# A change to a kernel

A Trainium2 kernel in raw Bass. Each change is traced through the code before it is run; then its result is given, and at the end why.

## The inputs

From the reference program:

~~~python
D_MODEL = 1024
BATCH = 1
SEQ = 512
DEPTH = 1
DEC_BATCH = 8
DEC_SEQ = 4
PAST_LEN = 1024
PAGE_SIZE = 128
D_CONV = D_MODEL // 2
CONV_W = 31
N_HEADS = 16
HEAD_DIM = D_MODEL // N_HEADS
N_KV_HEADS = 4
KV_GROUP = N_HEADS // N_KV_HEADS
IDX_HEADS = 8
IDX_DIM = 64
TOPK_MAX = 256
Q_BLOCK = 128
ROPE_THETA = 500000.0
ROPE_FRAC = 4
PEER_HEADS = 8
PEER_NKEYS = 128
PEER_N_EXPERTS = PEER_NKEYS * PEER_NKEYS
PEER_DQ = 128
PEER_TOPK = 16
PEER_BLOCK = 128
ALPHA = (2.0 * DEPTH) ** 0.25
BETA = (8.0 * DEPTH) ** -0.25
LN_EPS = 1e-5
kernel_name = 'gated_conformer_dsa_peer_decoder_step'
_gather_rows = jax.vmap(lambda a, i: jnp.take(a, i, axis=0))
_drawn_inputs = setup_inputs
def setup_inputs(seed: int = 0) -> dict:
    key = jax.random.key(seed)
    ks = jax.random.split(key, 24)
    n_pages = PAST_LEN // PAGE_SIZE
    n_used = DEC_BATCH * n_pages
    n_pool = n_used + max(1, n_used // 4)
    nrm = lambda k, shape: jax.random.normal(k, shape, dtype=jnp.float32)
    sizes, _ = _proj_layout()
    col_scale = jnp.concatenate([jnp.full((s,), sc, dtype=jnp.float32) for s, sc in
                                 zip(sizes, (1.0, 1.0, 1.0, BETA, 1.0, 1.0, 1.0, 1.0, 1.0))])
    page_table = jax.random.permutation(ks[0], n_pool)[:n_used].reshape(DEC_BATCH, n_pages).astype(jnp.int32)
    return {
        'x_prompt': nrm(ks[1], (BATCH, SEQ, D_MODEL)),
        'x_sample': nrm(ks[2], (DEC_BATCH, DEC_SEQ, D_MODEL)),
        'cache_k': nrm(ks[3], (n_pool, PAGE_SIZE, N_KV_HEADS, HEAD_DIM)),
        'cache_v': nrm(ks[4], (n_pool, PAGE_SIZE, N_KV_HEADS, HEAD_DIM)) * BETA,
        'cache_kidx': nrm(ks[5], (n_pool, PAGE_SIZE, IDX_DIM)),
        'state_conv': nrm(ks[6], (DEC_BATCH, CONV_W - 1, D_CONV)) * 0.5,
        'page_table': page_table,
        'w_in': nrm(ks[7], (D_MODEL, sum(sizes))) * D_MODEL ** -0.5 * col_scale,
        'conv_w': nrm(ks[8], (CONV_W, D_CONV)) * CONV_W ** -0.5,
        'conv_b': nrm(ks[9], (D_CONV,)) * 0.01,
        'conv_ln_g': 1.0 + 0.05 * nrm(ks[10], (D_CONV,)),
        'conv_ln_b': 0.01 * nrm(ks[11], (D_CONV,)),
        'w_conv_out': nrm(ks[12], (D_CONV, D_MODEL)) * D_CONV ** -0.5 * BETA,
        'w_out': nrm(ks[13], (D_MODEL, D_MODEL)) * D_MODEL ** -0.5 * BETA,
        'ln1_g': 1.0 + 0.05 * nrm(ks[14], (D_MODEL,)),
        'ln1_b': 0.01 * nrm(ks[15], (D_MODEL,)),
        'peer_w_query': nrm(ks[16], (D_MODEL, PEER_HEADS, PEER_DQ)) * D_MODEL ** -0.5,
        'peer_keys1': nrm(ks[17], (PEER_HEADS, PEER_NKEYS, PEER_DQ // 2)) * (PEER_DQ // 2) ** -0.5,
        'peer_keys2': nrm(ks[18], (PEER_HEADS, PEER_NKEYS, PEER_DQ // 2)) * (PEER_DQ // 2) ** -0.5,
        'peer_u': nrm(ks[19], (PEER_N_EXPERTS, D_MODEL)) * D_MODEL ** -0.5,
        'peer_v': nrm(ks[20], (PEER_N_EXPERTS, D_MODEL)) * BETA,
        'ln2_g': 1.0 + 0.05 * nrm(ks[21], (D_MODEL,)),
        'ln2_b': 0.01 * nrm(ks[22], (D_MODEL,)),
    }
def setup_inputs(seed=0):
    import zlib
    import numpy as np
    out = dict(_drawn_inputs(seed))
    spreads = {}
    factors = {'conv_b': 4.539, 'conv_ln_b': 6.29, 'ln2_b': 5.67}
    for name, (base, spread) in spreads.items():
        noise = np.random.default_rng([zlib.crc32(name.encode()), seed]).standard_normal(out[name].shape)
        drawn = base * np.exp(spread * noise) if base else spread * noise
        out[name] = __import__('jax').numpy.asarray(drawn.astype(out[name].dtype))
    for name, factor in factors.items():
        out[name] = (out[name] * factor).astype(out[name].dtype)
    return out
~~~

## The kernel

This version passes the check below. Parts that the changes do not touch are left out, as marked.

~~~python
from contextlib import ExitStack
import itertools
import numpy as np
import concourse.bass as bass
from concourse import mybir
F32 = mybir.dt.float32
U32 = mybir.dt.uint32
I32 = mybir.dt.int32
ALU = mybir.AluOpType
ACT = mybir.ActivationFunctionType
AX = mybir.AxisListType
P = 128
D_MODEL = 1024
SEQ = 512
N_TILES = SEQ // P
DEC_BATCH, DEC_SEQ = 8, 4
N_SAMPLE = DEC_BATCH * DEC_SEQ
N_TOKENS = SEQ + N_SAMPLE
PAST_LEN, PAGE = 1024, 128
N_PAGES = PAST_LEN // PAGE
N_POOL = 80
D_CONV, CONV_W = 512, 31
N_HEADS, HEAD_DIM, N_KV = 16, 64, 4
KV_GROUP = N_HEADS // N_KV
D_KV = N_KV * HEAD_DIM
IDX_HEADS, IDX_DIM = 8, 64
# ... lines 27 to 30 left out
PEER_HEADS, PEER_NKEYS, PEER_DQ, PEER_TOPK = 8, 128, 128, 16
SLOTS = PEER_HEADS * PEER_TOPK
# ... lines 33 to 35 left out
IDX_SCALE = (IDX_HEADS * IDX_DIM) ** -0.5
KC = D_MODEL // P
CC = D_CONV // P
# ... lines 39 to 41 left out
Z_A, Z_B = 0, D_CONV
Z_Q = Z_B + D_CONV
Z_K = Z_Q + N_HEADS * HEAD_DIM
Z_QI = Z_K + D_KV
Z_KI = Z_QI + IDX_HEADS * IDX_DIM
Z_V = Z_KI + IDX_DIM
Z_WI = Z_V + D_KV
Z_GC = Z_WI + IDX_HEADS
Z_GA = Z_GC + D_MODEL
Z_COLS = Z_GA + D_MODEL
N_ROT = (Z_V - Z_Q) // HEAD_DIM
HEAD_AT = [(2 * (i // 8) + i % 2) * KV_GROUP + i // 2 % KV_GROUP for i in range(N_HEADS)]
BLK = 512
N_BLK = Z_COLS // BLK
BLK_REST = Z_COLS - N_BLK * BLK
PLACES, W_PLACES, END_PLACES = 11, 6, 8
QUAD, N_QUADS, LONE = 32, 4, 2
CONV_PARAMS = CONV_W + 3
QB = 2 * DEC_SEQ
HALF = P // 2
DEC_PAIRS = DEC_BATCH // 2
S_HEADS = PEER_HEADS // 4
# ... lines 64 to 66 left out
def _build(nc, io, ctx):
# ... lines 68 to 70 left out
        def mark(self, ins):
            ins.then_inc(self.sem, 1)
            self.n += 1
            return self.n
        def until(self, n):
            self.eng.wait_ge(self.sem, n)
        def link(self, ins):
            self.until(self.mark(ins))
    def sb(name, cols, parts=P, dt=F32):
        return ctx.enter_context(nc.sbuf_tensor(name, [parts, cols], dt))
    w_conv_out = sb("w_conv_out_s", CC * D_MODEL)
    w_out = sb("w_out_s", KC * D_MODEL)
    w_query = sb("w_query_s", KC * D_MODEL)
    peer_keys = sb("peer_keys_s", PEER_HEADS * PEER_NKEYS)
    ident = sb("ident_s", P)
    conv_p = sb("conv_p", CC * CONV_PARAMS)
    rope = sb("rope_s", 2 * ROPE_DIM)
    zt = sb("zt", Z_COLS)
    small = sb("small", 944)
    z_stages = sb("z_stages", 2 * BLK)
    z_stage_b = z_stages[:, 0:BLK]
    N_PAIRS, IDX_PAIRS, KV_PAIRS = N_HEADS // 2, IDX_HEADS // 2, N_KV // 2
    keep = sb("keep", KV_PAIRS * SEQ + SEQ + N_TILES * D_KV)
    kT = keep[:, 0:1024]
    kiT = keep[:, 1024:1536]
# ... lines 96 to 99 left out
    soft_score = sb("soft_score", 6 * SEQ)
# ... lines 101 to 104 left out
    conv_acc = sb("conv_acc", D_CONV)
    causal = conv_acc
    U_COLS = CC * (P + CONV_W - 1)
    uah = sb("uah", U_COLS + 2 * D_MODEL)
    uT = uah[:, 0:U_COLS]
    actT = uah[:, U_COLS:U_COLS + D_MODEL]
    late = sb("late", D_MODEL + 4 * SLOTS + 8 * SLOTS)
# ... lines 112 to 121 left out
    bank = [ctx.enter_context(nc.psum_tensor(f"bank{i}", [P, BLK], F32)) for i in range(4)]
    acc = ctx.enter_context(nc.psum_tensor("acc", [P, D_MODEL], F32))
    wide = ctx.enter_context(nc.psum_tensor("wide", [P, D_MODEL], F32))
    s_bank = bank[0:2]
    t_bank = bank[2:4]
    zs = nc.dram_tensor("z_rows", (N_TILES + 1, P, Z_COLS), F32, kind="Internal").ap()
    att_s = nc.dram_tensor("att_sample", (DEC_BATCH, HALF, HEAD_DIM), F32, kind="Internal").ap()
# ... lines 129 to 143 left out
    wou = w_out[:, :].rearrange("p (c n) -> p c n", c=KC)
    wqu = w_query[:, :].rearrange("p (c n) -> p c n", c=KC)
    pk = peer_keys[:, :].rearrange("p (h n) -> p h n", h=PEER_HEADS)
    cp = conv_p[:, :].rearrange("p (c n) -> p c n", c=CC)
# ... lines 148 to 182 left out
    zero = small[:, 816:944]
# ... lines 184 to 199 left out
    def sem(name):
        return ctx.enter_context(nc.semaphore(name))
# ... lines 202 to 213 left out
    z_loaded = sem("z_loaded")
# ... lines 215 to 232 left out
    conv_done = sem("conv_done")
# ... lines 234 to 239 left out
    conv_mm = sem("conv_mm")
# ... lines 241 to 287 left out
    page_in = sem("page_in")
    kidx_in = [sem("kidx_in0"), sem("kidx_in1")]
    v_pages_in = [sem("v_pages_in0"), sem("v_pages_in1")]
    vnew_in = sem("vnew_in")
    w_query_back = sem("w_query_back")
    k_in = [sem("k_in0"), sem("k_in1")]
    s_idx_mm = sem("s_idx_mm")
    s_idx_relu = sem("s_idx_relu")
    s_idx_sum = sem("s_idx_sum")
    s_wsel = sem("s_wsel")
# ... lines 298 to 301 left out
    s_qk = sem("s_qk")
    s_max = sem("s_max")
    s_exp = sem("s_exp")
    s_pt = sem("s_pt")
    s_ptc = sem("s_ptc")
# ... lines 307 to 327 stand in the diff
        j_apart = soft_score[rows, at:at + 2 * 96].rearrange("p (j n) -> p j n", j=2)
# ... lines 329 to 344 stand in the diff
    page_s = small[0:1, 192:192 + DEC_BATCH * N_PAGES].bitcast(I32)
    S_T = N_TILES
    block = ctx.enter_context(nc.Block())
    GROUPS = 6
# ... lines 349 to 390 left out
               (0.497, 485.0), (0.51, 488.0), (0.537, 500.0), (0.541, 501.0), (0.549, 504.0), (0.558, 507.0),
               (0.56, 508.0), (0.618, 532.0), (0.63, 537.0), (0.638, 540.0), (0.648, 543.0), (0.65, 544.0),
               (0.69, 561.0), (0.70, 565.0), (0.71, 568.0), (0.982, 665.0), (1.0, 669.0))
    CLOCK_T = ((0.0, 0.0), (0.012, 10.0), (0.02, 12.0), (0.05, 22.0), (0.09, 36.0), (0.2, 75.0), (0.48, 160.0),
# ... lines 395 to 401 stand in the diff
        start = step_at(t - 1) + FRONT_LAG if t >= 2 else 0.0
        for x in pieces:
            yield start + float(np.interp(x, *zip(*clock)))
# ... lines 405 to 427 left out
    def idx_before(t):
        return sum(IDX_HEADS // heads_per_group(k, IDX_HEADS) for k in range(1, t))
# ... lines 430 to 434 left out
    def loads_of(t):
        return 48 * t + 32
    def rows_stored(t):
# ... lines 438 to 444 stand in the diff
    def dots_before(t):
        return t * SLOTS
    def sums_before(v):
# ... lines 448 to 450 left out
    def homes():
        last, landed, age, order = [None] * PLACES, [0] * PLACES, [0] * PLACES, None
        n_free, n_end = 3 * P // 4, [f for _, f in FETCHES].index(("v", LAST, 0))
        for n, (_, f) in enumerate(FETCHES):
# ... lines 455 to 464 left out
    HOMES = dict(homes())
# ... lines 466 to 485 left out
        while any(x.at is not None for x in strands):
# ... lines 487 to 490 left out
        for _ in merge(*pieces):
            pass
    @block.sync
    def _(sp):
# ... lines 495 to 499 left out
        def weight_half(slot, k, lo, hi):
            i, rows = block_of(k)[0], chunk_rows(k)
            src = io["w_in"][i][:, rows, lo:hi] if i < N_BLK else io["w_in_rest"]
# ... lines 503 to 537 left out
        def front(t):
# ... lines 539 to 547 left out
            if t == LAST:
                sp.wait_ge(u_ready, t + 1)
                sp.dma_start(io["conv_prompt"], zt[P - (CONV_W - 1):P, Z_A:Z_A + D_CONV]).then_inc(rows_out, 16)
# ... lines 551 to 554 left out
            sp.dma_start(io["k_prompt"][t], zt[:, Z_K:Z_K + D_KV]).then_inc(rows_out, 16)
            sp.dma_start(io["v_prompt"][t], zt[:, Z_V:Z_V + D_KV]).then_inc(rows_out, 16)
            sp.dma_start(io["kidx_prompt"][t], zt[:, Z_KI:Z_KI + IDX_DIM]).then_inc(rows_out, 16)
            if t == 1:
                yield 0.25
                sp.wait_ge(z_stored_b[0], blocks_stored(N_BLK + 1, 0) - 16)
                sp.dma_start(zt[:, Z_EARLY:], zs[1, :, Z_EARLY:]).then_inc(z_rest_in, 16)
# ... lines 562 to 564 left out
        def finish(t, params, y):
# ... lines 566 to 579 left out
            else:
                for j in range(N_QUADS):
                    rows, m = slice(QUAD * j, QUAD * j + N_SAMPLE // N_QUADS), N_SAMPLE // N_QUADS
                    sp.dma_start(io["y_sample"][m * j:m * (j + 1), :], y[rows, :]).then_inc(y_stored, 16)
# ... lines 584 to 596 stand in the diff
            tile_loads(S_T, n)
# ... lines 598 to 613 stand in the diff
                         io["state_conv"][:, DEC_SEQ:, :]).then_inc(rows_out, 16)
            sp.wait_ge(roped, S_T + 1)
# ... lines 616 to 628 stand in the diff
                for r in range(2):
                    for g in range(N_KV):
                        rows = slice(N_HEADS * g, N_HEADS * (g + 1))
# ... lines 632 to 660 stand in the diff
            for b in range(DEC_BATCH):
                rows = att_s[b].rearrange("(h q) d -> q h d", q=DEC_SEQ)
                dst = zt[b * DEC_SEQ:(b + 1) * DEC_SEQ, Z_Q:Z_Q + D_MODEL].rearrange("q (h d) -> q h d", h=N_HEADS)
                sp.dma_start(dst, rows).then_inc(scratch_in, 16)
            norm_loads(S_T, n, io["x_rows"][S_T, 0:n, :])
        run(first_pass(), second_pass(), *(timed(front(t), t) for t in range(N_TILES)), timed(front_sample(), S_T),
            *(finish(t, ln2_soft, soft[:, 0:D_MODEL]) for t in range(LAST - 1)), finish(LAST - 1, ln2_ring, y_ring))
        n = N_SAMPLE
# ... lines 669 to 684 left out
    def _(pool):
        for dst in (uT, kT, kiT, vrows):
            nc.gpsimd.memset(dst, 0.0).then_inc(s_zero, 1)
        nc.gpsimd.memset(zero, 0.0).then_inc(s_zero, 1)
        for dst, src in ((ident, "ident"), (conv_p, "conv_params")):
            pool.dma_start(dst[:, :], io[src]).then_inc(consts_in, 16)
# ... lines 691 to 693 left out
        def fetch(f, table, numbers):
            place, _, previous = HOMES[f]
# ... lines 696 to 713 left out
        for ready, dst, src in ((6, w_conv_out, "w_conv_out"), (12, w_out, "w_out"), (18, peer_keys, "peer_keys"),
                                (18, w_query, "w_query")):
            pool.wait_ge(w_used, ready)
            pool.dma_start(dst[:, :], io[src]).then_inc(weights_in[src], 16)
        for _, (table, tile, number) in FETCHES:
# ... lines 719 to 731 left out
    def _(act):
        chain = Chain(act, act_chain)
# ... lines 734 to 754 left out
        def store_blocks():
            for g in range(N_TARGETS * (N_BLK + 1)):
                i, j = g // N_TARGETS, g % N_TARGETS
                sample = j == N_TARGETS - 1
                width = width_of(i)
# ... lines 760 to 783 left out
        def copy_group(g, dst, src):
            act.wait_ge(transposed, g + 1)
            nc.scalar.copy(dst, src).then_inc(t_copied, 1)
# ... lines 787 to 849 left out
        def attention(t, lo, hi):
# ... lines 851 to 853 left out
            def exp(g):
                act.wait_ge(maxed, before + g + 1)
                for k in range(per):
                    at, cols = g * per + k, slice(k * seen, (k + 1) * seen)
# ... lines 858 to 910 left out
        def rectified(t):
            seen, per = (t + 1) * P, heads_per_group(t, IDX_HEADS)
            for g in range(IDX_HEADS // per):
                yield AT_IDX + 0.005 * per * g + 0.001
                act.wait_ge(idx_mm, idx_before(t) + g + 1)
                if g >= 2:
                    act.wait_ge(idx_used, (t - 1) * IDX_HEADS + per * (g - 1))
                nc.scalar.activation(sc2[:, g % 2, 0:per * seen], s_bank[g % 2][:, 0:per * seen],
                                     ACT.Relu).then_inc(idx_relu, 1)
        def front_sample():
# ... lines 921 to 934 stand in the diff
            act.wait_ge(transposed, base + 5)
            for c in range(CC):
                last = nc.scalar.copy(smp_uT[:, c, :, CONV_W - 1:],
# ... lines 938 to 961 stand in the diff
                    act.wait_ge(s_qk, p)
                for r in range(2):
                    new = slice((2 * p + r) * DEC_SEQ, (2 * p + r + 1) * DEC_SEQ)
                    for half in range(2):
                        rows = slice(HEAD_DIM * half, HEAD_DIM * (half + 1))
                        last = nc.scalar.copy(query_block(rows, r, half), smp_qall[rows, :, :, new])
                last.then_inc(s_qbd, 1)
            yield AT_S_ATT - 0.02
            queries_of(0)
            for p in range(DEC_PAIRS):
# ... lines 972 to 981 left out
                for j, (src, lo, hi) in enumerate(((t_bank[1], 0, 4), (wide[:, 0:BLK], 4, 8))):
                    yield at + (0.42 + 0.05 * j) * S_ATT_STEP
                    act.wait_ge(s_pt, p * 3 + j + 1)
                    if j == 0 and p:
                        act.wait_ge(s_pv, p)
                    nc.scalar.copy(smp_pt[:, lo:hi, :], src[:, :].rearrange("p (t n) -> p t n", t=4)).then_inc(s_ptc, 1)
                act.wait_ge(s_pt, p * 3 + 3)
# ... lines 989 to 997 stand in the diff
            act.wait_ge(dotted, dots_before(v) + n)
            nc.scalar.activation(gelu_a[:, 0:n], dots[:, 0:n], ACT.Gelu).then_inc(gelued, 1)
        def weights(v):
# ... lines 1001 to 1003 left out
            acc_v = wide if v == S_T else acc
            nc.scalar.copy(wT[:, 0:tokens(v)], acc_v[:, 0:tokens(v)]).then_inc(wT_ready, 1)
# ... lines 1006 to 1039 left out
    def _(pe):
        def first_pass():
            pe.wait_ge(xT_in, 16)
            for h in range(N_HALVES):
                i, half = block_of(h)
                lo, hi = needed(i)
                width, chunks = hi - lo, KC // 2 if h < 2 * N_BLK else KC
# ... lines 1047 to 1058 left out
        def second_pass():
            x = (xT_1, xT_2, xT_3, xT_s)
            for k in range(N_HALVES):
                i, half = block_of(k)
                width, chunks = width_of(i), KC // 2 if k < 2 * N_BLK else KC
# ... lines 1064 to 1088 left out
        def indices_T(u, n):
            pe.wait_ge(routed, heads_routed(u))
            if u == S_T:
                for k in range(N_QUADS):
                    rows = slice(QUAD * k, QUAD * (k + 1))
# ... lines 1094 to 1098 left out
        def transpose_group(dst, parts, n, width):
            for i, part in enumerate(parts):
                last = nc.tensor.transpose(dst[0:width, i * n:(i + 1) * n], part, ident[0:n, 0:n])
            last.then_inc(transposed, 1)
# ... lines 1103 to 1116 left out
        def conv(t, n):
# ... lines 1118 to 1136 left out
            if t == 0:
                pe.wait_ge(weights_in["w_conv_out"], 16)
            yield from product(wide, n, cy3, wco, CC, conv_mm, conv_at(0.51, n), conv_at(0.537, n))
        def tail(t, n):
# ... lines 1141 to 1147 left out
            yield from product(wide, n, aT3, wou, KC, out_mm, tail_at(0.56, n), tail_at(0.618, n))
            yield tail_at(0.638, n)
            pe.wait_ge(h_ready, t + 1)
            halves(h_of[t % 2], n, h_trans)
            yield tail_at(0.648, n)
            pe.wait_ge(h_copied, 2 * t + 2)
            if t == 0:
# ... lines 1155 to 1161 stand in the diff
                        yield tail_at(0.65 + 0.02 * r + 0.0025 * c, n)
                    last = nc.tensor.matmul(s_bank[r][0:n, :], aT3[:, c, 0:n], wqu[:, c, r * BLK:(r + 1) * BLK],
                                            start=(c == 0), stop=(c == KC - 1))
                last.then_inc(pq_mm, 1)
# ... lines 1166 to 1170 left out
            for j in range(2 if t == S_T else 0):
                rows = slice(64 * j, 64 * j + 64)
# ... lines 1173 to 1179 left out
            for j in range(0 if t == S_T else 4):
                rows = slice(64 * (j % 2), 64 * (j % 2) + 64)
# ... lines 1182 to 1210 left out
        def front(t):
            first = groups_before(t)
            pairs = lambda col, k: [zt[:, col + P * i:col + P * (i + 1)] for i in range(k)]
            def index_keys():
                ki = zt[:, Z_KI:Z_KI + IDX_DIM]
# ... lines 1216 to 1252 left out
        def attention(t, at, lo, hi):
# ... lines 1254 to 1279 left out
            for g in range(n_groups):
# ... lines 1281 to 1292 left out
                if t and g == n_groups // 2:
                    pe.wait_ge(conv_done, t + 1)
# ... lines 1295 to 1303 left out
        def front_sample():
            n = N_SAMPLE
            base = groups_before(N_TILES)
            yield 0.02
            indices_T(LAST, P)
# ... lines 1309 to 1319 stand in the diff
            pe.wait_ge(t_copied, base + 3)
            transpose_group(t_bank[0], [zt[0:n, Z_A + P * c:Z_A + P * (c + 1)] for c in range(CC)], n, P)
            yield 0.04
# ... lines 1323 to 1353 stand in the diff
                        yield at + step * i
                    if i == 2 and p:
                        pe.wait_ge(s_ptc, 3 * p)
                    for j in range(3):
                        for r in range(2):
                            b, rows = 2 * p + r, slice(HALF * r, HALF * (r + 1))
# ... lines 1360 to 1366 stand in the diff
                                                    skip_group_check=True)
                last.then_inc(s_qk, 1)
            yield AT_S_ATT - 0.02
            pe.wait_ge(s_bias, 1)
            yield from scores(0, AT_S_ATT - 0.02, 0.005)
            for p in range(DEC_PAIRS):
                at = AT_S_ATT + p * S_ATT_STEP
                yield at + 0.4 * S_ATT_STEP
                pe.wait_ge(s_exp, p + 1)
                for dst, lo in ((t_bank[1], 0), (wide, 4)):
                    for j in range(4):
                        last = nc.tensor.transpose(dst[:, j * P:(j + 1) * P], smp_p[:, (lo + j) * P:(lo + j + 1) * P],
                                                   ident[:, :])
                    last.then_inc(s_pt, 1)
                nc.tensor.transpose(t_bank[0][0:DEC_SEQ, P:2 * P], smp_p[:, PAST_LEN:], ident[:, :]).then_inc(s_pt, 1)
                if p + 1 < DEC_PAIRS:
                    yield at + 0.5 * S_ATT_STEP
# ... lines 1384 to 1391 stand in the diff
                for j in range(N_PAGES + 1):
                    for r in range(2):
                        rows, values = (P, smp_v[r][:, j, :]) if j < N_PAGES else (DEC_SEQ, smp_vnew[:, 2 * p + r, :])
                        last = nc.tensor.matmul(wide[HALF * r:HALF * (r + 1), BLK:BLK + D_KV],
                                                smp_pt[0:rows, j, HALF * r:HALF * (r + 1)], values, start=(j == 0),
                                                stop=(j == N_PAGES), skip_group_check=True)
                last.then_inc(s_pv, 1)
            yield from tail(S_T, n)
        def weights_T(v):
# ... lines 1401 to 1406 left out
            if v == S_T:
                pe.wait_ge(h_rows_in, 16 * N_QUADS)
                for k in range(N_QUADS):
                    rows = slice(QUAD * k, QUAD * (k + 1))
# ... lines 1411 to 1413 left out
            else:
                nc.tensor.transpose(acc_v[:, 0:P], w_v, ident[:, :]).then_inc(w_trans, 1)
            pe.wait_ge(alpha_ready, 1)
            pe.wait_ge(wT_ready, v + 1)
            for half in range(2):
                last = nc.tensor.matmul(acc_v[:, half * BLK:(half + 1) * BLK], alpha_id,
                                        h_of[v % 2][:, half * BLK:(half + 1) * BLK], start=True, stop=False,
                                        skip_group_check=True)
            last.then_inc(h_added, 1)
        def expert_pair(v, i):
# ... lines 1424 to 1426 left out
            for k in (i, i + 1):
                place, landed, _ = HOMES["v", v, k]
# ... lines 1429 to 1455 left out
    def _(dve):
        chains = [Chain(dve, x) for x in dve_chain]
        ln2 = Chain(dve, ln2_chain)
        V = nc.vector
# ... lines 1460 to 1489 left out
        def norm(chain, dst, src, n, width, number, second=False):
# ... lines 1491 to 1591 left out
        def taps(t, lo, hi):
            chain, last = chains[t], [0] * CC
            for k in range(CONV_W):
# ... lines 1595 to 1597 left out
                for c in range(CC):
                    src = uT3[:, c, k:k + P]
                    if k == 0:
                        ins = V.tensor_scalar(ca3[:, c, :], src, cp[:, c, 0:1], cp[:, c, CONV_W:CONV_W + 1], ALU.mult,
                                              ALU.add)
                    else:
                        chain.until(last[c])
                        ins = V.scalar_tensor_tensor(ca3[:, c, :], src, cp[:, c, k:k + 1], ca3[:, c, :], ALU.mult,
# ... lines 1606 to 1619 left out
        def attention(t, lo, hi):
# ... lines 1621 to 1623 left out
            for g in range(n_groups):
# ... lines 1625 to 1628 left out
                for k in range(per):
                    h, cols = g * per + k, slice(k * seen, (k + 1) * seen)
# ... lines 1631 to 1634 left out
                heads = slice(g * per, (g + 1) * per)
# ... lines 1636 to 1642 left out
        def front(t):
# ... lines 1644 to 1646 left out
            if t == 0:
# ... lines 1648 to 1653 left out
                V.nop().then_inc(conv_done, 1)
            else:
# ... lines 1656 to 1660 left out
                for x in range(IDX_HEADS):
# ... lines 1662 to 1665 left out
                    V.scalar_tensor_tensor(score[:, 0:seen], sc2[:, g % 2, k * seen:(k + 1) * seen], wi_s[:, h:h + 1],
                                           causal[:, 0:seen] if x == 0 else score[:, 0:seen], ALU.mult,
                                           ALU.add).then_inc(idx_used, 1)
                    dve.wait_ge(idx_used, (t - 1) * IDX_HEADS + x + 1)
# ... lines 1670 to 1676 left out
            V.tensor_tensor(zt[:, Z_Q:Z_Q + D_MODEL].rearrange("p (h d) -> p h d", h=N_HEADS),
                            wide[:, :].rearrange("p (h d) -> p h d", h=N_HEADS),
                            row_inv[:, :].unsqueeze(2).to_broadcast([P, N_HEADS, HEAD_DIM]),
                            ALU.mult).then_inc(att_ready, 1)
            yield from conv(t, P)
            yield from tail(t, P)
# ... lines 1683 to 1715 stand in the diff
            yield from merge(conv(S_T, n),
                             (take_top(chain, smp_score, TOPK_SAMPLE // 8, AT_S_TOPK + 0.001, AT_S_ATT - 0.02)))
            chain.link(V.tensor_scalar(smp_score, smp_score, TAKEN_LIMIT, MASKED, ALU.is_gt, ALU.mult))
            new = smp_score[:, PAST_LEN:]
            V.tensor_tensor(new, new, smp_causal, ALU.add).then_inc(s_bias, 1)
            def maximum(b):
                dve.wait_ge(s_qk, b + 1)
                V.tensor_reduce(smp_stat[:, 0:1], s_bank[0][:, :], AX.X, ALU.max)
# ... lines 1724 to 1726 left out
                V.tensor_scalar(smp_stat[:, 4:5], smp_stat[:, 3:4], -ATT_SCALE, None, ALU.mult).then_inc(s_max, 1)
            yield AT_S_ATT
            maximum(0)
            for p in range(DEC_PAIRS):
# ... lines 1731 to 1738 left out
                dve.wait_ge(s_pv, p + 1)
                if p:
                    dve.wait_ge(s_rows, 128 * p)
                V.tensor_scalar(smp_o, wide[:, BLK:BLK + D_KV], smp_stat[:, 9:10], None, ALU.mult).then_inc(s_o, 1)
            yield AT_S_TAIL
            dve.wait_ge(scratch_in, 16 * DEC_BATCH)
# ... lines 1745 to 1752 left out
        def dot(t, s):
            place, landed, _ = HOMES["u", t, s]
# ... lines 1755 to 1802 left out
def kernel(**inputs):
# ... lines 1804 to 1825 left out
    keys = np.concatenate([a["peer_keys1"].transpose(2, 0, 1), a["peer_keys2"].transpose(2, 0, 1)], 0)
# ... lines 1827 to 1834 left out
    choose = (n[None, None, :] == batch[None, :, None] * DEC_SEQ + (n % DEC_SEQ)[:, None, None]).astype(f)
# ... lines 1836 to 1883 left out
    io = {}
    for name, array in arrays.items():
        io[name] = nc.dram_tensor(name, array.shape, mybir.dt.from_np(array.dtype), kind="ExternalInput").ap()
    for name, shape in outputs.items():
        io[name] = nc.dram_tensor(name, shape, F32, kind="ExternalOutput").ap()
# ... lines 1889 to 1902 left out
~~~

## The check

Each version is built for the chip and then run in the instruction-level simulator with its race detector on. The run must end, and the outputs must be finite and agree with the reference within bounds. A version can fail by a data race, a semaphore race, a deadlock, NaN or inf, wrong values, a read of memory that it has not written, or a refusal by the build. The simulator fills memory that was never written with NaN and refuses most reads of bytes that still belong to an earlier tile.

## Change 1, to the kernel above

~~~diff
--- before.py
+++ after.py
@@ -307,21 +307,26 @@
     s_pv = sem("s_pv")
     s_o = sem("s_o")
     s_rows = sem("s_rows")
-    s_new = sem("s_new")
+    sel_in = sem("sel_in")
+    s_wi = sem("s_wi")
+    s_wit = sem("s_wit")
     s_zero = sem("s_zero")
     K_COLS = L_SAMPLE
-    kv_buf = w_query[:, :].rearrange("p (i n) -> p i n", i=2)
-    smp_k = [kv_buf[:, i, 0:2 * PAST_LEN].rearrange("p (j n) -> p j n", j=2) for i in range(2)]
-    smp_v = [kv_buf[:, i, 2 * PAST_LEN:].rearrange("p (t n) -> p t n", t=N_PAGES) for i in range(2)]
+    KV_COLS = PAST_LEN * D_KV // P
+    key_units = [w_query[:, 0:2 * KV_COLS], w_conv_out[:, :]]
+    smp_k = [[u[:, r * KV_COLS:(r + 1) * KV_COLS] for r in range(2)] for u in key_units]
+    smp_k4 = [[x.rearrange("p (t j n) -> p j t n", t=N_PAGES, j=2) for x in u] for u in smp_k]
+    smp_v = [w_query[:, (2 + r) * KV_COLS:(3 + r) * KV_COLS].rearrange("p (t n) -> p t n", t=N_PAGES) for r in range(2)]
     smp_vnew = zt[0:DEC_SEQ, 0:DEC_BATCH * D_KV].rearrange("p (b n) -> p b n", b=DEC_BATCH)
-    smp_kinew = kiT[0:IDX_DIM, 0:32]
+    smp_kinew = kiT[:, 0:32]
     smp_knew = kiT[:, 32:96].rearrange("p (j n) -> p j n", j=2)
     smp_e = vrows[0:N_SAMPLE, :].rearrange("p (b n) -> p b n", b=DEC_BATCH)
     smp_p = soft_score[:, 0:K_COLS]
-    smp_ki = [soft_score[0:IDX_DIM, K_COLS:K_COLS + PAST_LEN], keep[0:IDX_DIM, 0:PAST_LEN]]
-    smp_wb = [soft_score[0:N_SAMPLE, 2056 + 32 * i:2088 + 32 * i] for i in range(2)]
-    smp_qi = [soft_score[0:IDX_DIM, 2120 + 32 * i:2152 + 32 * i].rearrange("p (h n) -> p h n", h=IDX_HEADS)
-              for i in range(2)]
+    smp_ki = [soft_score[:, K_COLS:K_COLS + PAST_LEN], keep[:, 0:PAST_LEN]]
+    smp_wi = soft_score[0:N_SAMPLE, 2056:2184]
+    smp_wb = [conv_acc[:, P + 32 * r:P + 32 * (r + 1)] for r in range(2)]
+    smp_sel = conv_acc[:, P + 64:2 * P].rearrange("p (r n) -> p r n", r=2)
+    smp_taps = soft_score[:, 2560:2560 + 2 * DEC_BATCH * CONV_W].rearrange("p (c b k) -> p c b k", c=2, b=DEC_BATCH)
     smp_qbd = soft_score[:, 2184:2440].rearrange("p (r j n) -> p r j n", r=2, j=2)
     def query_block(rows, r, half):
         at = 2184 + P * r + N_HEADS * half
@@ -329,16 +334,13 @@
         return j_apart[:, :, 0:N_HEADS].rearrange("p j (h q) -> p j h q", q=DEC_SEQ)
     smp_o = conv_acc[:, 256:512]
     smp_score = uah[0:N_SAMPLE, 0:K_COLS]
-    smp_relu = [late[0:N_SAMPLE, 0:BLK], late[0:N_SAMPLE, BLK:2 * BLK], uah[0:N_SAMPLE, K_COLS:K_COLS + DEC_SEQ]]
+    smp_relu = [late[:, 0:BLK], late[:, BLK:2 * BLK], uah[:, K_COLS:K_COLS + DEC_SEQ]]
     smp_uTf = queries[:, 0:CC * DEC_BATCH * 34]
     smp_uT = smp_uTf.rearrange("p (c b n) -> p c b n", c=CC, b=DEC_BATCH)
-    smp_qiT = kiT[0:IDX_DIM, 96:352]
+    smp_qiT = kiT[:, 96:352]
     smp_pt = queries[:, 0:1152].rearrange("p (t n) -> p t n", t=N_PAGES + 1)
     smp_qall = queries[:, 1152:1472].rearrange("p (j h n) -> p j h n", j=2, h=KV_GROUP)
-    smp_choose = zt[0:N_SAMPLE, Z_B:Z_B + 256]
-    smp_sel = smp_choose.rearrange("p (b n) -> p b n", b=DEC_BATCH)
     smp_causal = small[0:N_SAMPLE, 168:168 + DEC_SEQ]
-    smp_wi = small[0:N_SAMPLE, 160:168]
     smp_stat = small[:, 176:190]
     smp_acc3 = conv_acc[:, 0:CC * N_SAMPLE].rearrange("p (c b n) -> p c b n", c=CC, b=DEC_BATCH)
     smp_acc = conv_acc[:, 0:CC * N_SAMPLE].rearrange("p (c n) -> p c n", c=CC)
@@ -395,7 +397,7 @@
                (0.497, 165.0), (0.51, 168.0), (0.537, 177.0), (0.541, 178.0), (0.549, 181.0), (0.558, 185.0),
                (0.56, 186.0), (0.618, 204.0), (0.63, 209.0), (0.638, 212.0), (0.648, 215.0), (0.65, 216.0),
                (0.69, 234.0), (0.70, 238.0), (0.71, 241.0), (0.982, 340.0), (1.0, 344.0))
-    CLOCK_S = ((0.0, 0.0), (0.04, 35.0), (0.21, 120.0), (0.48, 230.0), (0.84, 335.0), (1.18, 405.0), (1.3, 420.0))
+    CLOCK_S = ((0.0, 0.0), (0.04, 32.0), (0.21, 72.0), (0.48, 190.0), (0.84, 300.0), (1.18, 370.0), (1.3, 385.0))
     FRONT_LAG, FINISH_LAG, LN2_LAG = 103.0, 318.0, 20.0
     def timed(pieces, t):
         clock = (CLOCK_0, CLOCK_1)[t] if t < 2 else CLOCK_T if t < S_T else CLOCK_S
@@ -438,7 +440,8 @@
         return 48 * t + 48 + (16 if t == LAST else 0) if t < S_T else 48 * N_TILES + 16 + 80
     AT_IDX, AT_TOPK, AT_ATT, AT_TAIL, AT_PEER = 0.05, 0.09, 0.20, 0.48, 0.71
     AT_S_SUM, AT_S_TOPK, AT_S_ATT, AT_S_TAIL, AT_S_END = 0.04, 0.21, 0.48, 0.84, 1.18
-    S_IDX_STEP = (AT_S_TOPK - AT_S_SUM) / DEC_BATCH
+    S_ROUNDS, S_PER_ROUND = 2, 4
+    S_IDX_STEP = (AT_S_TOPK - AT_S_SUM) / S_ROUNDS
     S_ATT_STEP = (AT_S_TAIL - AT_S_ATT) / (DEC_PAIRS + 0.2)
     def tokens(v):
         return N_SAMPLE if v == S_T else P
@@ -584,13 +587,15 @@
         def page(b, j):
             at = b * N_PAGES + j
             return sp.value_load(page_s[0:1, at:at + 1], min_val=0, max_val=N_POOL - 1)
-        def index_pages(b):
-            pages = [page(b, j) for j in range(N_PAGES)]
-            if b >= 2:
-                sp.wait_ge(s_idx_mm, b - 1)
-            for j in range(N_PAGES):
-                sp.dma_start(smp_ki[b % 2][:, j * PAGE:(j + 1) * PAGE],
-                             io["kidx_T"][pages[j]]).then_inc(kidx_in[b % 2], 16)
+        def index_pages(r):
+            if r:
+                sp.wait_ge(s_idx_mm, r)
+            for k in range(S_PER_ROUND):
+                pages = [page(S_PER_ROUND * r + k, j) for j in range(N_PAGES)]
+                rows = slice(IDX_DIM * (k % 2), IDX_DIM * (k % 2) + IDX_DIM)
+                for j in range(N_PAGES):
+                    sp.dma_start(smp_ki[k // 2][rows, j * PAGE:(j + 1) * PAGE],
+                                 io["kidx_T"][pages[j]]).then_inc(kidx_in[r], 16)
         def front_sample():
             n = N_SAMPLE
             yield 0.0
@@ -598,16 +603,14 @@
             sp.dma_start(smp_causal, io["causal_sample"]).then_inc(z_loaded, 16)
             sp.dma_start(smp_uTf, io["state_T"]).then_inc(page_in, 16)
             sp.dma_start(vrows[0:n, :], io["spread"]).then_inc(page_in, 16)
-            for h in range(IDX_HEADS):
-                sp.dma_start(smp_wi[h * DEC_SEQ:(h + 1) * DEC_SEQ, :],
-                             zs[S_T, 0:n, Z_WI + h].rearrange("(b q) -> q b", q=DEC_SEQ),
-                             allow_slow_non_contiguous=True).then_inc(page_in, 16)
             sp.wait_ge(table_in, 16)
             sp.wait_ge(y_stored, 16 * (N_TILES - 2))
-            for b in range(2):
-                index_pages(b)
+            index_pages(0)
             sp.wait_ge(u_ready, S_T + 1)
-            sp.dma_start(smp_choose, io["choose"]).then_inc(page_in, 16)
+            for k in range(S_PER_ROUND):
+                sp.dma_start(smp_sel[N_SAMPLE * k:N_SAMPLE * (k + 1)],
+                             io["choose"].rearrange("p (r k n) -> p r k n", r=S_ROUNDS,
+                                                    k=S_PER_ROUND)[:, :, k, :]).then_inc(sel_in, 16)
             sp.dma_start(io["conv_sample"][:, CONV_W - 1 - DEC_SEQ:, :],
                          zt[0:n, Z_A:Z_A + D_CONV]).then_inc(rows_out, 16)
             sp.dma_start(io["conv_sample"][:, 0:CONV_W - 1 - DEC_SEQ, :],
@@ -616,13 +619,12 @@
             sp.dma_start(io["k_sample"], zt[0:n, Z_K:Z_K + D_KV]).then_inc(rows_out, 16)
             sp.dma_start(io["v_sample"], zt[0:n, Z_V:Z_V + D_KV]).then_inc(rows_out, 16)
             sp.dma_start(io["kidx_sample"], zt[0:n, Z_KI:Z_KI + IDX_DIM]).then_inc(rows_out, 16)
-            for b in range(2, DEC_BATCH):
-                yield AT_S_SUM + (b - 1) * S_IDX_STEP
-                index_pages(b)
+            yield AT_S_SUM + 0.3 * S_IDX_STEP
+            index_pages(1)
             yield AT_S_TOPK + 0.01
             sp.wait_ge(rows_out, rows_stored(S_T))
             sp.wait_ge(t_copied, groups_before(N_TILES) + 5)
-            sp.wait_ge(s_wsel, DEC_BATCH)
+            sp.wait_ge(s_wit, 1)
             sp.dma_start(smp_vnew, zs[S_T, 0:n, Z_V:Z_V + D_KV].rearrange("(b q) n -> q b n", q=DEC_SEQ)).then_inc(vnew_in, 16)
             def store_pair(p):
                 sp.wait_ge(s_o, p + 1)
@@ -632,29 +634,33 @@
                         sp.dma_start(att_s[2 * p + r, rows, :],
                                      smp_o[HALF * r + rows.start:HALF * r + rows.stop,
                                            HEAD_DIM * g:HEAD_DIM * (g + 1)]).then_inc(s_rows, 16)
-            for p in range(DEC_PAIRS):
-                if p:
-                    yield AT_S_ATT + (p - 0.6) * S_ATT_STEP
-                pages = [[page(2 * p + r, j) for j in range(N_PAGES)] for r in range(2)]
-                if p:
-                    sp.wait_ge(s_qk, p)
+            def load_keys(p):
                 for r in range(2):
+                    pages = [page(2 * p + r, j) for j in range(N_PAGES)]
                     for j in range(N_PAGES):
-                        sp.dma_start(smp_k[r][:, :, j * PAGE:(j + 1) * PAGE],
-                                     io["cache_kT"][pages[r][j]].rearrange("p (j n) -> p j n", j=2)).then_inc(k_in[r], 16)
-                if p:
-                    yield AT_S_ATT + (p + 0.0) * S_ATT_STEP
-                    sp.wait_ge(s_pv, p)
+                        sp.dma_start(smp_k[p % 2][r][:, j * D_KV:(j + 1) * D_KV],
+                                     io["cache_kT"][pages[j]]).then_inc(k_in[p % 2], 16)
+            def load_values(p):
                 for r in range(2):
+                    pages = [page(2 * p + r, j) for j in range(N_PAGES)]
                     for j in range(N_PAGES):
-                        sp.dma_start(smp_v[r][:, j, :], io["cache_v"][pages[r][j]]).then_inc(v_pages_in[r], 16)
-                if p:
-                    store_pair(p - 1)
-            yield AT_S_ATT + (DEC_PAIRS - 0.6) * S_ATT_STEP
-            sp.wait_ge(s_qk, DEC_PAIRS)
-            for r in range(2):
-                cols = slice(2 * r * D_MODEL * 2, (2 * r + 1) * D_MODEL * 2)
-                sp.dma_start(w_query[:, cols], io["w_query"][:, cols]).then_inc(w_query_back, 16)
+                        sp.dma_start(smp_v[r][:, j, :], io["cache_v"][pages[j]]).then_inc(v_pages_in[p % 2], 16)
+            load_keys(0)
+            load_values(0)
+            yield AT_S_TOPK + 0.14
+            sp.wait_ge(conv_mm, S_T + 1)
+            load_keys(1)
+            for p in range(DEC_PAIRS - 1):
+                yield AT_S_ATT + (p + 0.3) * S_ATT_STEP
+                sp.wait_ge(s_qk, p + 1)
+                if p + 2 < DEC_PAIRS:
+                    load_keys(p + 2)
+                else:
+                    sp.dma_start(w_query[:, 0:2 * KV_COLS], io["w_query"][:, 0:2 * KV_COLS]).then_inc(w_query_back, 16)
+                yield AT_S_ATT + (p + 0.9) * S_ATT_STEP
+                sp.wait_ge(s_pv, p + 1)
+                load_values(p + 1)
+                store_pair(p)
             yield AT_S_TAIL - 0.01
             store_pair(DEC_PAIRS - 1)
             sp.wait_ge(s_rows, 128 * DEC_PAIRS)
@@ -921,14 +927,15 @@
             n = N_SAMPLE
             yield 0.0
             gates(S_T, n)
-            act.wait_ge(page_in, 16 * 11)
+            act.wait_ge(page_in, 16 * 2)
             base = groups_before(N_TILES)
             yield 0.025
             transposed_indices(LAST, P)
             copy_group(base, smp_knew, t_bank[0][:, 0:2 * n].rearrange("p (j n) -> p j n", j=2))
-            copy_group(base + 1, smp_kinew, t_bank[1][0:IDX_DIM, 0:n])
+            copy_group(base + 1, smp_kinew, t_bank[1][:, 0:n])
             yield 0.03
-            copy_group(base + 2, smp_qiT, t_bank[0][0:IDX_DIM, 0:IDX_HEADS * n])
+            copy_group(base + 2, smp_qiT.rearrange("p (b h q) -> p h b q", b=DEC_BATCH, h=IDX_HEADS),
+                       t_bank[0][:, 0:IDX_HEADS * n].rearrange("p (h b q) -> p h b q", h=IDX_HEADS, b=DEC_BATCH))
             act.wait_ge(s_zero, 6)
             copy_group(base + 3, smp_qall[:, :, :, 0:n],
                        t_bank[1][:, 0:8 * n].rearrange("p (j h n) -> p j h n", j=2, h=KV_GROUP))
@@ -938,24 +945,16 @@
                                       t_bank[0][:, c * n:(c + 1) * n].rearrange("p (b q) -> p b q", b=DEC_BATCH))
             last.then_inc(t_copied, 1)
             act.wait_ge(t_copied, base + 5)
-            act.sem_inc(s_idx_sum, 2)
-            act.sem_inc(s_idx_relu, 1)
-            qi_all = smp_qiT.rearrange("p (h n) -> p h n", h=IDX_HEADS)
-            for b in range(DEC_BATCH):
-                new = slice(b * DEC_SEQ, (b + 1) * DEC_SEQ)
-                yield AT_S_SUM + b * S_IDX_STEP
-                if b >= 2:
-                    act.wait_ge(s_idx_mm, b - 1)
-                nc.scalar.copy(smp_qi[b % 2], qi_all[:, :, new]).then_inc(s_new, 1)
-                yield AT_S_SUM + (b + 0.3) * S_IDX_STEP
-                act.wait_ge(s_idx_mm, b + 1)
-                act.wait_ge(s_idx_sum, b + 2)
-                if b == 0:
+            for r in range(S_ROUNDS):
+                yield AT_S_SUM + (r + 0.3) * S_IDX_STEP
+                act.wait_ge(s_idx_mm, r + 1)
+                if r:
+                    act.wait_ge(s_idx_sum, r)
+                else:
                     act.wait_ge(h_added, N_TILES - 1)
-                nc.scalar.activation(smp_relu[0], s_bank[0][0:n, :], ACT.Relu)
-                nc.scalar.activation(smp_relu[1], s_bank[1][0:n, :], ACT.Relu)
-                nc.scalar.activation(smp_relu[2], t_bank[0][0:n, 0:DEC_SEQ],
-                                     ACT.Relu).then_inc(s_idx_relu, 1)
+                nc.scalar.activation(smp_relu[0], s_bank[0][:, :], ACT.Relu)
+                nc.scalar.activation(smp_relu[1], s_bank[1][:, :], ACT.Relu)
+                nc.scalar.activation(smp_relu[2], t_bank[0][:, 0:DEC_SEQ], ACT.Relu).then_inc(s_idx_relu, 1)
             yield from conv(S_T, n)
             def queries_of(p):
                 if p:
@@ -989,9 +988,7 @@
                 nc.scalar.copy(smp_pt[0:DEC_SEQ, 8, :], t_bank[0][0:DEC_SEQ, P:2 * P]).then_inc(s_ptc, 1)
             yield AT_S_TAIL - 0.005
             act.wait_ge(s_pv, DEC_PAIRS)
-            for r in range(2):
-                cols = slice((2 * r + 1) * D_MODEL * 2, (2 * r + 2) * D_MODEL * 2)
-                act.dma_start(w_query[:, cols], io["w_query"][:, cols]).then_inc(w_query_back, 16)
+            act.dma_start(w_query[:, 2 * KV_COLS:], io["w_query"][:, 2 * KV_COLS:]).then_inc(w_query_back, 16)
             yield from tail(S_T, n)
         def activations(v):
             n = Q_SLOTS if v == S_T else SLOTS
@@ -1155,7 +1152,7 @@
                 pe.wait_ge(weights_in["w_query"], 16)
                 pe.wait_ge(weights_in["peer_keys"], 16)
             if n == N_SAMPLE:
-                pe.wait_ge(w_query_back, 64)
+                pe.wait_ge(w_query_back, 32)
             for r in range(2):
                 for c in range(KC):
                     if c % 2 == 0:
@@ -1309,11 +1306,16 @@
             pe.wait_ge(roped, S_T + 1)
             transpose_group(t_bank[0], [zt[0:n, Z_K + P * j:Z_K + P * (j + 1)] for j in range(2)], n, P)
             pe.wait_ge(eT_ready, S_T)
-            transpose_group(t_bank[1], [zt[0:n, Z_KI:Z_KI + IDX_DIM]], n, IDX_DIM)
+            upper = slice(IDX_DIM, 2 * IDX_DIM)
+            ki, heads = zt[0:n, Z_KI:Z_KI + IDX_DIM], [zt[0:n, Z_QI + IDX_DIM * h:Z_QI + IDX_DIM * (h + 1)]
+                                                       for h in range(IDX_HEADS)]
+            nc.tensor.matmul(t_bank[1][upper, 0:n], ki, ident[0:n, 0:n], start=True, stop=True)
+            transpose_group(t_bank[1], [ki], n, IDX_DIM)
             yield 0.028
             pe.wait_ge(t_copied, base + 1)
-            transpose_group(t_bank[0], [zt[0:n, Z_QI + IDX_DIM * h:Z_QI + IDX_DIM * (h + 1)] for h in range(IDX_HEADS)],
-                            n, IDX_DIM)
+            for h in range(IDX_HEADS):
+                nc.tensor.matmul(t_bank[0][upper, h * n:(h + 1) * n], heads[h], ident[0:n, 0:n], start=True, stop=True)
+            transpose_group(t_bank[0], heads, n, IDX_DIM)
             pe.wait_ge(t_copied, base + 2)
             transpose_group(t_bank[1], [zt[0:n, Z_Q + P * j:Z_Q + P * (j + 1)] for j in range(8)], n, P)
             yield 0.034
@@ -1323,31 +1325,34 @@
             pe.wait_ge(t_copied, base + 5)
             spans = ((s_bank[0], wide[:, 0:BLK], 0, BLK), (s_bank[1], wide[:, BLK:], BLK, BLK),
                      (t_bank[0], t_bank[1], 2 * BLK, DEC_SEQ))
-            for _, dst, col, width in spans:
-                start_from = (zero[0:n, 0:n], wou[0:n, 0, 0:BLK]) if width == BLK else (ident[0:n, 0:n], smp_causal)
-                nc.tensor.matmul(dst[0:n, 0:width], *start_from, start=True, stop=False, skip_group_check=True)
-            for b in range(DEC_BATCH):
-                new = slice(b * DEC_SEQ, (b + 1) * DEC_SEQ)
-                yield AT_S_SUM + (b + 0.1) * S_IDX_STEP
-                pe.wait_ge(s_idx_relu, b + 1)
-                pe.wait_ge(kidx_in[b % 2], 128 * (b // 2) + 128)
-                pe.wait_ge(s_new, b + 1)
+            pe.wait_ge(s_wi, 1)
+            nc.tensor.matmul(wide[:, BLK:BLK + n], smp_wi, ident[0:n, 0:n], start=True, stop=True).then_inc(s_wit, 1)
+            nc.tensor.matmul(t_bank[1][0:n, 0:DEC_SEQ], ident[0:n, 0:n], smp_causal, start=True, stop=False,
+                             skip_group_check=True)
+            for r in range(S_ROUNDS):
+                yield AT_S_SUM + (r + 0.1) * S_IDX_STEP
+                pe.wait_ge(kidx_in[r], 16 * S_PER_ROUND * N_PAGES)
+                if r:
+                    pe.wait_ge(s_idx_relu, r)
                 for src, _, col, width in spans:
-                    last = nc.tensor.matmul(src[0:n, 0:width], smp_qi[b % 2].rearrange("p h q -> p (h q)"),
-                                            smp_ki[b % 2][:, col:col + width] if width == BLK else smp_kinew[:, new],
-                                            start=True, stop=True)
+                    for k in range(S_PER_ROUND):
+                        b, rows = S_PER_ROUND * r + k, slice(IDX_DIM * (k % 2), IDX_DIM * (k % 2) + IDX_DIM)
+                        keys = smp_ki[k // 2][rows, col:col + width] if width == BLK else \
+                            smp_kinew[rows, b * DEC_SEQ:(b + 1) * DEC_SEQ]
+                        last = nc.tensor.matmul(src[n * k:n * (k + 1), 0:width], smp_qiT[rows, n * b:n * (b + 1)], keys,
+                                                start=True, stop=True, skip_group_check=True)
                 last.then_inc(s_idx_mm, 1)
-                yield AT_S_SUM + (b + 0.5) * S_IDX_STEP
-                pe.wait_ge(s_idx_relu, b + 2)
-                pe.wait_ge(s_wsel, b + 1)
+                yield AT_S_SUM + (r + 0.5) * S_IDX_STEP
+                pe.wait_ge(s_idx_relu, r + 1)
+                pe.wait_ge(s_wsel, r + 1)
                 for (_, dst, _, width), rectified in zip(spans, smp_relu):
-                    last = nc.tensor.matmul(dst[0:n, 0:width], smp_wb[b % 2], rectified, start=False,
-                                            stop=False, skip_group_check=True)
+                    last = nc.tensor.matmul(dst[0:n, 0:width], smp_wb[r], rectified,
+                                            start=(r == 0 and width == BLK), stop=(r == S_ROUNDS - 1),
+                                            skip_group_check=True)
                 last.then_inc(s_idx_sum, 1)
             yield from conv(S_T, n)
             def scores(p, at, step):
-                for r in range(2):
-                    pe.wait_ge(k_in[r], 128 * p + 128)
+                pe.wait_ge(k_in[p % 2], 256 * (p // 2) + 256)
                 pe.wait_ge(s_qbd, p + 1)
                 for i, (dst, _, col, width) in enumerate(spans):
                     if i:
@@ -1360,7 +1365,7 @@
                             if j == 0:
                                 lhs, rhs = smp_e[:, b, 0:HALF], smp_score[:, col:col + width]
                             elif width == BLK:
-                                lhs, rhs = smp_qbd[:, r, j - 1, :], smp_k[r][:, j - 1, col:col + width]
+                                lhs, rhs = smp_qbd[:, r, j - 1, :], smp_k4[p % 2][r][:, j - 1, col // PAGE:(col + width) // PAGE, :]
                             else:
                                 lhs, rhs = smp_qbd[:, r, j - 1, :], smp_knew[:, j - 1, b * DEC_SEQ:(b + 1) * DEC_SEQ]
                             last = nc.tensor.matmul(dst[rows, 0:width], lhs, rhs, start=(j == 0), stop=(j == 2),
@@ -1384,8 +1389,7 @@
                     yield from scores(p + 1, at + 0.5 * S_ATT_STEP, 0.1 * S_ATT_STEP)
                 yield at + 0.8 * S_ATT_STEP
                 pe.wait_ge(s_ptc, p * 3 + 3)
-                for r in range(2):
-                    pe.wait_ge(v_pages_in[r], 128 * p + 128)
+                pe.wait_ge(v_pages_in[p % 2], 256 * (p // 2) + 256)
                 pe.wait_ge(vnew_in, 16)
                 if p:
                     pe.wait_ge(s_o, p)
@@ -1683,33 +1687,31 @@
         def front_sample():
             n, chain = N_SAMPLE, chains[S_T]
             yield 0.0
+            dve.wait_ge(z_loaded, loads_of(S_T))
+            V.tensor_copy(smp_wi.rearrange("p (k h q) -> p k h q", k=S_PER_ROUND, h=IDX_HEADS),
+                          zt[0:n, Z_WI:Z_WI + IDX_HEADS].unsqueeze(1).unsqueeze(3).to_broadcast(
+                              [n, S_PER_ROUND, IDX_HEADS, DEC_SEQ])).then_inc(s_wi, 1)
             rotate(S_T, n)
             yield 0.04
-            dve.wait_ge(page_in, 16 * 11)
+            dve.wait_ge(s_wit, 1)
+            dve.wait_ge(page_in, 16 * 2)
+            dve.wait_ge(sel_in, 16 * S_PER_ROUND)
+            for r in range(S_ROUNDS):
+                V.scalar_tensor_tensor(smp_wb[r], wide[:, BLK:BLK + n], IDX_SCALE, smp_sel[:, r, :], ALU.mult,
+                                       ALU.mult).then_inc(s_wsel, 1)
             dve.wait_ge(t_copied, groups_before(N_TILES) + 5)
-            def weights_of(b):
-                dve.wait_ge(s_idx_sum, b + 1)
-                V.tensor_scalar(smp_wb[b % 2], smp_sel[:, b, :], smp_wi[:, b:b + 1], IDX_SCALE, ALU.mult,
-                                ALU.mult).then_inc(s_wsel, 1)
-            m = [0] * CC
-            for k in range(CONV_W):
-                if k % 4 == 0:
-                    yield AT_S_SUM + k // 4 * S_IDX_STEP
-                    weights_of(k // 4)
-                elif k % 2 == 0:
-                    yield AT_S_SUM + k / 4 * S_IDX_STEP
-                for c in range(CC):
-                    src, dst = smp_uT[:, c, :, k:k + DEC_SEQ], smp_acc3[:, c]
-                    if k == 0:
-                        ins = V.tensor_scalar(dst, src, cp[:, c, 0:1], cp[:, c, CONV_W:CONV_W + 1], ALU.mult, ALU.add)
-                    else:
-                        chain.until(m[c])
-                        ins = V.scalar_tensor_tensor(dst, src, cp[:, c, k:k + 1], dst, ALU.mult, ALU.add)
-                    m[c] = chain.mark(ins)
-            chain.until(max(m))
-            V.nop().then_inc(conv_done, 1)
+            for x in range(2 * DEC_SEQ):
+                c, q = x // DEC_SEQ * 2, x % DEC_SEQ
+                yield AT_S_SUM + 0.01 + x * 0.05 * S_IDX_STEP
+                chain.link(V.tensor_tensor(smp_taps, smp_uT[:, c:c + 2, :, q:q + CONV_W],
+                                           cp[:, c:c + 2, 0:CONV_W].unsqueeze(2).to_broadcast([P, 2, DEC_BATCH, CONV_W]),
+                                           ALU.mult))
+                m = chain.mark(V.tensor_reduce(smp_acc3[:, c:c + 2, :, q], smp_taps, AX.X, ALU.add))
+            chain.until(m)
+            V.tensor_tensor(smp_acc, smp_acc, cp[:, :, CONV_W:CONV_W + 1].to_broadcast([P, CC, n]),
+                            ALU.add).then_inc(conv_done, 1)
             yield AT_S_TOPK
-            dve.wait_ge(s_idx_sum, DEC_BATCH + 2)
+            dve.wait_ge(s_idx_sum, S_ROUNDS)
             chain.mark(V.tensor_copy(smp_score[:, 0:2 * BLK], wide[0:n, :]))
             chain.link(V.tensor_copy(smp_score[:, 2 * BLK:], t_bank[1][0:n, 0:DEC_SEQ]))
             V.nop().then_inc(s_summed_out, 1)
~~~

### Trace

1. Hunks in order.
- Names: `s_new` goes; `sel_in`, `s_wi`, `s_wit` come. Keys move to `w_query[:, 0:4096]` and `w_conv_out`, values to `w_query[:, 4096:]`. `smp_ki`, `smp_relu`, `smp_kinew`, `smp_qiT` widen to 128 partitions. `smp_wi` and `smp_taps` sit in `soft_score`, `smp_wb` and `smp_sel` in `conv_acc`.
- Clock: `CLOCK_S`, `S_ROUNDS = 2`, `S_PER_ROUND = 4`.
- SP: `index_pages` by round, `sel_in` loads, `load_keys`/`load_values`.
- ACT: `page_in` at 32, full-height ReLUs, one `w_query` restore.
- PE: upper-half copies through matmul, transposed weights in `wide[:, 512:544]`, packed index matmuls, two sum rounds, new key view.
- DVE: broadcast `smp_wi`, `smp_wb` from PSUM, convolution by product and reduce.

2. Key and value space. `KV_COLS` = 1024*256/128 = 2048. `w_query` has 8192 columns, four such pieces; `w_conv_out` has 4096, two. `smp_k4` splits 2048 as t=8, j=2, n=128. For col 512 it takes pages 4 to 7, so 4*128 = 512 moving columns against a 512-column output. The element count agrees, and the page's j and n keep their order.

3. Small layouts. `K_COLS` is 1028, since `smp_p` holds 1024 past and 4 new columns. `smp_ki[0]` ends at 2052, `smp_wi` is 2056:2184, `smp_qbd` 2184:2440. The largest `query_block` slice ends at 2184+128+16+192 = 2520. `smp_taps` is 2560 to 3056, under 3072. In `conv_acc`, the accumulator is 0:128, `smp_wb` 128:192, `smp_sel` 192:256, `smp_o` 256:512. No overlap.

4. Key semaphores. `load_keys(p)` issues 16 DMAs, 256 on `k_in[p % 2]`. Waits for p = 0, 1, 2, 3 are 256, 256, 512, 512. Pair 2 loads only after `sp.wait_ge(s_qk, 1)`, which follows PE's wait on pair 0, so no two loads on one semaphore are in flight together. Values for p+1 follow `sp.wait_ge(s_pv, p + 1)`. The counts close.

5. Is `w_query` restored whole? At p = 2 SP waits `s_qk` 3, so pairs 0 and 2 are done with unit 0, and it restores the first 4096 columns. ACT restores the rest after `s_pv` 4. Two DMAs give 32, matching `pe.wait_ge(w_query_back, 32)`. `load_keys(1)` overwrites `w_conv_out` after `conv_mm` reaches 5. The increment count inside `product` is left out; one per tile would make 5 the sample's own.

6. Index pages. One round issues 4*8 DMAs, 512 counts, on its own `kidx_in[r]`; PE waits 16*4*8 = 512. Round 1 overwrites only after `s_idx_mm` 1. Batch k uses buffer k//2 and rows 64*(k%2), and PE reads the same.

7. Upper halves. `matmul(t_bank[1][upper, 0:n], ki, ident)` gives ki.T on partitions 64 to 127, and `transpose_group` fills 0 to 63. ACT copies all 128 after the group's increment. For queries the copy turns (h b q) into (b h q), so `smp_qiT[rows, 32b:32b+32]` is batch b's heads by queries. Both halves are written before the packed reads, which follow `t_copied` base+5.

8. Packed outputs. k = 0..3 writes partitions 0, 32, 64, 96, from row halves 0, 64, 0, 64. Do different row tiles collide? The Trainium skill's PSUM page measures the error for different row tiles in one bank and quadrant; here each quadrant has one row tile. The tiling guide quoted there says row tiles must not share a bank at once, a hardware warning that remains, though the simulator need not expose it.

9. Weight values. `wide[32k+4h+q, 512+m]` = `smp_wi[m, 32k+4h+q]` = the head weight of token m. `choose[i,b,m]` is one when m = 4b + i%4, and its r, k split makes b = 4r+k. The product selects the right token. `smp_sel` is four DMAs, 64 counts, waited in full. The source `zt[..., Z_WI:]` is awaited by `loads_of(S_T)` = 224; which DMAs make up 224 is left out.

10. ReLU buffers. Round 0 waits `h_added` 3 before writing `late`; round 1 waits `s_idx_sum` 1 and `s_idx_mm` 2. PE's second packed group waits `s_idx_relu` 1. With the initial increments gone, the numbers still line up. The `t_bank[1]` sum is opened by the causal matmul and uses start=False; the two `wide` sums use start=True at r = 0.

11. Who still reads `wide[:, 512:544]` at that start=True? PE writes it and increments `s_wit`. DVE then issues two reads:
`for r in range(S_ROUNDS): V.scalar_tensor_tensor(smp_wb[r], wide[:, BLK:BLK + n], ...).then_inc(s_wsel, 1)`.
The r = 0 read raises `s_wsel` to 1, the r = 1 read to 2. PE's first sum waits `pe.wait_ge(s_wsel, r + 1)`, which is 1, then writes `wide[0:32, 512:1024]`. Those bytes include columns 512:544 of partitions 0 to 31, which the second DVE instruction reads.

12. Does another wait order the second read? `s_idx_relu` 1 comes from ACT after `s_idx_mm` and `h_added`, both PE counts. `kidx_in[0]` comes from SP DMAs. DVE's later `conv_done` is awaited only after the sum rounds. No printed wait in `front_sample` on PE needs `s_wsel` 2. The strands for experts interleaved between yields could carry an order through ring places freed by dots, but their waits are left out. The DVE order is at 0.04 and the PE sum at 0.0825, about ten clock units later: a lead in emission, not an order. On the printed lines this is a write after an unordered read, in one bank and quadrant.

13. Convolution. u is 34 wide, q+31 is at most 34, and taps are 2*8*31 = 496. The product is linked before each reduce. The next product overwrites `smp_taps` behind a reduce on the same engine, a strict FIFO with a drain per op, so the read comes first. `chain.until(m)` with the last reduce covers all eight, and the bias is added once.

14. `smp_vnew` overwrites `zt[0:4, 0:2048]`. `choose` no longer lives there, and `t_copied` base+5 covers the PE reads, `rows_out` the stores. `s_wit` covers the weight matmul, whose `smp_wi` source is the DVE copy already taken from `zt`.

15. Weighing. Counts, layouts and values close. The open fault is step 11: PE's round-0 sum into `wide` against DVE's round-1 weight read. It would be met in the first index sum, before any output. Only an incidental chain through the left-out expert strands could hide it. The forecast is a data race, with real doubt for that chain.

Verdict before the run: it fails with a data race (chance of passing: 42 in 100).

### Result

The version failed with a data race.

~~~text
PsumBankConflict: PSUM bank conflict (core 0): PE WRITE(wide) and the earlier DVE READ(wide) both use PSUM bank 7, partitions 0-31, and nothing orders them: the earlier instruction is DVE instruction #2303 and engine PE is only synchronized with DVE instructions through #2302.
Prior Instruction I-16397 : DVE TensorScalarPtr out=[dt.float32@conv_acc_set+160:[[512, 128], [1, 32]]] in=[dt.float32@wide_set+512:[[1024, 128], [1, 32]], 0.04419417382415922, dt.float32@conv_acc_set+224:[[512, 128], [1, 32]]] op0=AluOpType.mult reverse0=False op1=AluOpType.mult reverse1=False apply_transpose=False is_tensor_scalar_addr=False is_scalar_tensor_tensor=True is_tensor_tensor_scan=False negate_second_output=False  update:S[s_wsel]++1
Current Instruction I-11926 :  PE Matmult out=[dt.float32@wide_set+512:[[1024, 32], [1, 512]]] in=[dt.float32@late_set+512:[[2560, 128], [1, 512]], dt.float32@conv_acc_set+128:[[512, 128], [1, 32]]] start_tensor_calc=True stop_tensor_calc=False tile_size=(128, 32) tile_position=(0, 0) 
~~~

## Trying a fix

Steps 11 and 12 found this. The earlier DVE instruction #2303 is the r = 1 weight read of `wide+512:544`; PE, synchronized through #2302 by `s_wsel` 1, starts its round-0 sum over 512 columns. Waiting for `S_ROUNDS` counts before every sum covers both reads.

~~~diff
--- before.py
+++ after.py
@@ -1345,5 +1345,5 @@
                 yield AT_S_SUM + (r + 0.5) * S_IDX_STEP
                 pe.wait_ge(s_idx_relu, r + 1)
-                pe.wait_ge(s_wsel, r + 1)
+                pe.wait_ge(s_wsel, S_ROUNDS)
                 for (_, dst, _, width), rectified in zip(spans, smp_relu):
                     last = nc.tensor.matmul(dst[0:n, 0:width], smp_wb[r], rectified,
~~~

Both weight reads must complete before PE writes the second bank of `wide`. DVE issues them together after `s_wit`, and neither needs an index sum, so the higher count adds no waiting cycle; it also orders both `smp_wb` writes before their use. The remaining doubt is a second fault hidden by the early stop: the `smp_taps` convolution, the alternating key units, or the `w_query` restore, whose surroundings are partly left out. Chance of passing: 77 in 100.

The patched version failed with a data race.

~~~text
RaceCondition: Single-core race (core 0)
WRITE(soft_score) without proper synchronization with prior op READ(soft_score) which is DVE instruction #2307, but this WRITE is only synchronized with DVE instructions through #2306.
Prior Instruction I-16403 : DVE TensorReduce wait:S[dve_chain4]>=2 out=[dt.float32@conv_acc_set:[[512, 128], [4, 16]]] in=[dt.float32@soft_score_set+2560:[[3072, 128], [31, 16], [1, 31]]] op=AluOpType.add axis=AxisListType.X  update:S[dve_chain4]++1
Current Instruction I-16404 : DVE TensorTensor out=[dt.float32@soft_score_set+2560:[[3072, 128], [1, 496]]] in=[dt.float32@queries_set+1:[[1536, 128], [34, 16], [1, 31]], dt.float32@conv_p_set:[[136, 128], [34, 2], [0, 8], [1, 31]]] op=AluOpType.mult  update:S[dve_chain4]++1
~~~

### A second try, on top of the first

The first fault is gone and another that it hid now shows. Prior I-16403, DVE #2307, is the `tensor_reduce` reading `smp_taps` at `soft_score+2560`. Current I-16404 is the x = 1 product, source `queries+1`, overwriting those 496 columns; it is synchronized only through #2306, the x = 0 product. `chain.link` waits for each product, but `chain.mark` on the reduce only counts it, and `chain.until(m)` stands after the loop. Step 13 trusted DVE queue order, which the check does not accept as a wait. The set-off line is `m = chain.mark(V.tensor_reduce(...))`. A repair can await each reduce before the next product. Moving `chain.until(m)` into the loop does so for all seven overwrites, and its last pass still precedes the bias add.

~~~diff
--- before.py
+++ after.py
@@ -1708,5 +1708,5 @@
                                            ALU.mult))
                 m = chain.mark(V.tensor_reduce(smp_acc3[:, c:c + 2, :, q], smp_taps, AX.X, ALU.add))
-            chain.until(m)
+                chain.until(m)
             V.tensor_tensor(smp_acc, smp_acc, cp[:, :, CONV_W:CONV_W + 1].to_broadcast([P, CC, n]),
                             ALU.add).then_inc(conv_done, 1)
~~~

Every product now starts after the reduce that read its buffer, and the bias add after all eight reduces. The wait names a count that DVE itself has just queued, so no count changes and no waiting cycle arises. Still untried are the bias add's readers in the left-out convolution lines, the second index round, the key units in attention and the `w_query` restore; a third hidden fault among these is the main doubt. Chance of passing: 76 in 100.

The patched version passed the check.

The run confirms that both waits together satisfy the check; the patched version was not run on a chip, and the second was never run without the first. The patch cures both unordered pairs. It gives up any overlap between a reduce and the next product, which the shared `smp_taps` rules out anyway. The same wait could come from `chain.link` on the reduce. No other printed place needs it.

## Why change 1 failed

The rule comes from the message's own name: accesses of two engines to one PSUM bank and quadrant, here a PE write and an earlier DVE read, must be ordered, whichever columns they touch. Before the change `smp_wb` was not built from `wide`: the head weights came by DMA into `small`, and each `smp_wb` was built from SBUF.

The second fault's rule is that the check wants a wait or an explicit drain even between two DVE instructions when the later one overwrites a buffer that the earlier one reads and that it does not itself read. The old convolution had no shared product buffer, and each tap after the first awaited its accumulator through `chain.until(m[c])`.

A chip is exposed to the first fault: the Trainium skill's PSUM page says that such an overlap raises `PSUM_COLLISION` and can return wrong data, and the weights could be overwritten first. Whether a chip would meet the second is not shown.

The trace in hindsight. The forecast was right, by the cause the message names. Steps 11 and 12 decided it. A second fault stood behind it, and step 13 had cleared that one.

Step 12's "No printed wait in `front_sample` on PE needs `s_wsel` 2" is false as worded: `pe.wait_ge(s_wsel, r + 1)` asks for 2 at r = 1. That wait stands after the round-0 write, so the conclusion is unchanged.

Step 13's "a drain per op, so the read comes first" does not hold for the check, which reported the next product against the reduce. It also claims too much of a chip: the Trainium skill's VectorE page says that an instruction that is not held starts earlier. `mark` alone counts the reduce and waits for nothing.

Step 15 is false in "before any output": `io["k_prompt"][t]` and its neighbours are stored in `front(t)`, ahead of the sample's sums. Its "The open fault is step 11" missed the second one.

Steps 5, 9 and 12 leaned on left-out lines. The first result settles step 12's doubt about the expert strands: they gave no order. The patched version's pass is consistent with steps 5 and 9 but does not show the left-out counts. Step 8's row-tile warning stays open for a chip.

To carry over. When a change parks a temporary in a PSUM bank that a later accumulation uses, count every read of the temporary and make the first later matmul into that bank and quadrant, whichever columns it writes, wait for the last of them, not only for the one whose result it uses. When a loop reuses one buffer, await its reader before the next write, between two DVE instructions too (there a wait or an explicit drain), unless the later one itself reads that buffer and overwrites it in place.
